# A change to a kernel

A Trainium2 kernel in raw Bass. Each change is traced through the code before it is run; then its result is given, and at the end why.

## The inputs

From the reference program:

~~~python
D_MODEL = 1024
BATCH = 1
SEQ = 256
DEPTH = 1
NSA_WIDTH = D_MODEL // 2
POOL_WIDTH = D_MODEL // 4
SGU_WIDTH = D_MODEL // 4
MIX_WIDTH = NSA_WIDTH + POOL_WIDTH + SGU_WIDTH
NSA_HEADS = 8
NSA_KV_GROUPS = 2
HEADS_PER_GROUP = NSA_HEADS // NSA_KV_GROUPS
HEAD_DIM = NSA_WIDTH // NSA_HEADS
KV_WIDTH = NSA_KV_GROUPS * HEAD_DIM
GATE_WIDTH = NSA_HEADS * 3
CMP_STRIDE = 16
CMP_LEN = 2 * CMP_STRIDE
CMP_HIDDEN = 2 * HEAD_DIM
SEL_BLOCK = 64
SEL_TOPK = 16
N_LOCAL_SEL = 2
SEL_RATIO = SEL_BLOCK // CMP_STRIDE
SEL_AGG = (1.0, 2.0, 2.0, 2.0, 1.0)
FORCE_SCORE = 1e9
WINDOW = 512
Q_BLOCK = 128
REL_BUCKETS = 32
REL_MAX_DIST = 1024
POOL_WINDOWS = (2, 4, 8, 16)
POOL_GROUPS = len(POOL_WINDOWS)
POOL_CH = POOL_WIDTH // POOL_GROUPS
SGU_GROUPS = 4
SGU_CH = SGU_WIDTH // SGU_GROUPS
SGU_CHUNK = 128
IN_WIDTHS = (NSA_WIDTH, KV_WIDTH, KV_WIDTH, KV_WIDTH, KV_WIDTH, KV_WIDTH, KV_WIDTH,
             GATE_WIDTH, POOL_WIDTH, SGU_WIDTH, SGU_WIDTH)
MEM_LEN = 256
def setup_inputs(seed=0):
    out = dict(first_inputs(seed))
    for name, value in second_inputs(seed + 1).items():
        if name != "x":
            out[name + "_2"] = value
    return out
def setup_inputs(seed=0):
    import zlib
    import numpy as np
    out = dict(_drawn_inputs(seed))
    spreads = {}
    factors = {'cmp_b1': 8.0,
     'cmp_b2': 8.0,
     'sgu_norm_b': 8.0,
     'conv_b': 6.864,
     'mlstm_head_norm_w_2': 7.432}
    for name, (base, spread) in spreads.items():
        noise = np.random.default_rng([zlib.crc32(name.encode()), seed]).standard_normal(out[name].shape)
        drawn = base * np.exp(spread * noise) if base else spread * noise
        out[name] = __import__('jax').numpy.asarray(drawn.astype(out[name].dtype))
    for name, factor in factors.items():
        out[name] = (out[name] * factor).astype(out[name].dtype)
    return out
~~~

## The kernel

This version passes the check below. Parts that the changes do not touch are left out, as marked.

~~~python
from contextlib import ExitStack
import concourse.bass as bass
from concourse import mybir
F32 = mybir.dt.float32
F32R = mybir.dt.float32r
ALU = mybir.AluOpType
ACT = mybir.ActivationFunctionType
AX = mybir.AxisListType
P = 128
S = 256
META = 16
T = META + S
D = 1024
KT = D // P
HEADS, GROUPS, HD = 8, 2, 64
# ... lines 16 to 19 left out
E_TILES = 16
# ... lines 21 to 24 left out
MASKED = -1.0e30
STRIPS = 4
# ... lines 27 to 35 stand in the diff
for _name, _n in _LAYOUT:
    CHUNK[_name] = NCHUNKS
    NCHUNKS += _n
_TILES = dict(sgu_v=1, cmp=1, vsw=1, sgu_mix=1, pool_mix=2, mv=2, mv2=2, down=8, conv_out=8, lout=2, oz=8)
TILE = {}
_t = 0
for _name, _n in _LAYOUT:
    TILE[_name] = _t
# ... lines 44 to 55 left out
NORM_X, NORM_MEM, NORM_MIX, NORM_X1, NORM_MEMOUT, NORM_X2, NORM_FFN, NORM_H0, NORM_H1, NORM_FINAL = range(10)
PRE_X, PRE_H1 = range(2)
RAW_X1, RAW_X2, RAW_H0, RAW_H1 = range(4)
ACT_MEM = 4
ACT_FFN = ACT_MEM + MEM_HEADS
ACT_CONV = ACT_FFN + FFN_TILES
# ... lines 62 to 67 stand in the diff
L_PARTS = S + S + P
L_META, L_FIRST, L_SECOND = slice(0, S), slice(S, 2 * S), slice(2 * S, L_PARTS)
META_ROWS = 96
# ... lines 71 to 74 left out
class Chain:
    def __init__(self, eng, sem):
        self.eng, self.sem, self.count = eng, sem, 0
        self.earlier = 0
    def begin_round(self, i, notes):
        self.earlier, self.body_end = notes * i, self.count + notes
    def end_rounds(self, rounds, notes):
        assert self.count == self.body_end
        self.earlier, self.count = 0, self.count + notes * (rounds - 1)
    def note(self, ins):
        ins.then_inc(self.sem, 1)
        self.count += 1
        return ins
    def wait(self):
        self.eng.wait_ge(self.sem, self.count + self.earlier)
    def link(self, ins):
        self.note(ins)
        self.wait()
def build(nc, weights, x_in, mem_in, meta_in, params, final_gain, rel_bias, onehot, out, bias_rows):
    with ExitStack() as ctx:
        def sb(name, shape, dt=F32):
            return ctx.enter_context(nc.sbuf_tensor(name, shape, dt))
        def sem(name):
            return ctx.enter_context(nc.semaphore(name))
        def psum(name, cols):
            return ctx.enter_context(nc.psum_tensor(name, [P, cols], F32))
        raw = sb("raw", [P, SLOTS, D])
        w_hi = sb("w_hi", [P, SLOTS, D], F32R)
        w_lo = sb("w_lo", [P, SLOTS, D], F32R)
# ... lines 104 to 108 left out
        AH = sb("AH", [P, E_TILES * T], F32R)
        AL = sb("AL", [P, E_TILES * T], F32R)
        cst = sb("cst", [P, NCOLS])
        ident = sb("ident", [P, P])
# ... lines 113 to 117 left out
        rstd = sb("rstd", [P, T])
# ... lines 119 to 122 left out
        small = sb("small", [P, 160])
# ... lines 124 to 126 left out
        def ar(off, *dims):
            n = 1
            for d in dims:
                n *= d
            v = AR[:, off:off + n]
            if len(dims) == 1:
                return v
            if len(dims) == 2:
                return v.rearrange("p (a b) -> p a b", a=dims[0])
            if len(dims) == 3:
                return v.rearrange("p (a b c) -> p a b c", a=dims[0], b=dims[1])
            return v.rearrange("p (a b c d) -> p a b c d", a=dims[0], b=dims[1], c=dims[2])
# ... lines 139 to 141 left out
        RF = ar(2048, 16, 2, 2, 16)
# ... lines 143 to 147 left out
        Vtok = ar(6144, 2, 2, P)
# ... lines 149 to 151 left out
        kS = ar(10496, 2, S)
# ... lines 153 to 159 stand in the diff
        KTm = ar(8448, KT, S)
# ... lines 161 to 169 left out
        t512 = ar(11552, 512)
        ch = ar(4096, S)
        SS = sb("SS", [P, T])
        pick = sb("pick", [P, STRIPS])
        final_row = ar(3584, D)
        scaled = ar(0, 2, 512)
        final = ar(1024, 2, D)
        squares = [ar(at, 512) for at in (3072, 4608, 5120, 5632)]
# ... lines 178 to 201 left out
        lk = yv.rearrange("p (a b) -> p a b", a=KT)
        lq = sqv[:, 0:2048].rearrange("p (a b) -> p a b", a=KT)
# ... lines 204 to 208 left out
        def v_meta(h, rows=slice(0, META_ROWS)):
            return mh_flat[rows, h * L_COLS:(h + 1) * L_COLS] if h < 3 else ml_flat[rows, 0:L_COLS]
        PL = mh_flat[:, 3 * L_COLS:3 * L_COLS + S + P]
        PH = ml_flat[:, L_COLS:L_COLS + L_PARTS]
# ... lines 213 to 216 left out
        PF = ar(8216, L_PARTS)
# ... lines 218 to 223 stand in the diff
        gF = ar(6960, T)
# ... lines 225 to 230 left out
        rstd_tok = small[:, 62:64]
# ... lines 232 to 238 left out
        SC = psum("scores", 1024)
        PTB = psum("turned", 1024)
        OB = [psum("outs0", 512), psum("outs1", 512)]
# ... lines 242 to 247 left out
        rf_zero, sum_ready, cmp_hidden, cmp_copied, rest_pool = (
            sem("rf_zero"), sem("sum_ready"), sem("cmp_hidden"), sem("cmp_copied"), sem("rest_pool"))
        rel_loaded = sem("rel_loaded")
        token_rstd, shifted, rf_ready, rf_hi, gate_exp, swapped = (
            sem("token_rstd"), sem("shifted"), sem("rf_ready"), sem("rf_hi"), sem("gate_exp"),
            sem("swapped"))
        bias_stored, bias_loaded, out_stored = sem("bias_stored"), sem("bias_loaded"), sem("out_stored")
        weights_loaded = [sem(f"weights_loaded{s}") for s in range(SLOTS)]
        hi_ready, lo_ready, chunk_done = sem("hi_ready"), sem("lo_ready"), sem("chunk_done")
        evacuated = [sem("evacuated0"), sem("evacuated1")]
        consts_ready = sem("consts_ready")
        sgu_masked = sem("sgu_masked")
        sq_ready, stat_ready, root_ready = sem("sq_ready"), sem("stat_ready"), sem("root_ready")
        inverted, rstd_spread = sem("inverted"), sem("rstd_spread")
        mem_sq, last_sq, mem_rstd = sem("mem_sq"), sem("last_sq"), sem("mem_rstd")
        raw_hi, raw_lo, squared_rstd, u_tapped = sem("raw_hi"), sem("raw_lo"), sem("squared_rstd"), sem("u_tapped")
# ... lines 264 to 270 left out
        cmp_in = sem("cmp_in")
        cmp_out, cmp_kv = sem("cmp_out"), sem("cmp_kv")
        pc_zero, hc_zero, vx_zero, sc_masked = sem("pc_zero"), sem("hc_zero"), sem("vx_zero"), sem("sc_masked")
        sgu_gelu, sgu_var, sgu_root, sgu_normed, sgu_mixed = (
# ... lines 275 to 281 stand in the diff
            sem("scores"), sem("max_ready"), sem("exped"), sem("probs"), sem("turned"), sem("copied"), sem("outs"))
        m_scores, m_max, m_exped, m_probs, m_turned, m_copied, m_outs = (
            sem("m_scores"), sem("m_max"), sem("m_exped"), sem("m_probs"), sem("m_turned"), sem("m_copied"), sem("m_outs"))
        f_init, f_gelu = sem("f_init"), sem("f_gelu")
# ... lines 286 to 292 stand in the diff
        l_den, l_squared, l_mean, l_root, l_scaled = (
# ... lines 294 to 299 left out
        def acc(t):
            return ACC[t % 2]
# ... lines 302 to 309 left out
        def wait_evacuated(eng, t, i=0):
            eng.wait_ge(evacuated[t % 2], t // 2 + 1 + 2 * i)
        def wait_chunk(eng, n, i=0):
            eng.wait_ge(chunk_done, n + 1 + 4 * i)
        def freed(ins, t):
            ins.then_inc(evacuated[t % 2], 1)
        def wait_y(eng, update):
            eng.wait_ge(y_ready, 7 * update + 7)
            wait_evacuated(eng, TILE[("w_out", "mo", "down")[update]] + KT - 1)
# ... lines 319 to 322 left out
        def wait_rstd(eng, e):
            eng.wait_ge(rstd_ready, (NORM_X, NORM_X1, NORM_X2, NORM_H0, NORM_H1).index(e) + 1)
# ... lines 325 to 328 left out
        def l_out(part, e):
            h, v = e // 4, e % 4
            return (VHI if part is AH else VLO)[v // 2][:, h, v % 2 * S:(v % 2 + 1) * S]
        def v_cols(w):
            return slice(w * P, (w + 1) * P) if w < 2 else slice(258 + (w - 2) * P, 258 + (w - 1) * P)
# ... lines 334 to 339 stand in the diff
            return a_lo(k) if k < 16 else ML[:, k - 16, :]
        block = ctx.enter_context(nc.Block())
        @block.sync
        def _(sp):
            def load(n, i=0):
                if n >= SLOTS:
                    sp.wait_ge(lo_ready, n - SLOTS + 1 + 4 * i)
                sp.dma_start(raw[:, n % SLOTS, :], weights[n + 4 * i]).then_inc(weights_loaded[n % SLOTS], 16)
# ... lines 348 to 375 left out
        def _(pool):
            chain = Chain(pool, pool_steps)
            def sum_squares(ready, lo):
                ready(0)
                for m in range(1, KT - 1):
                    ready(m)
                    ins = nc.gpsimd.tensor_tensor(SS[:, lo:T], SQ[:, 0, lo:T] if m == 1 else SS[:, lo:T], SQ[:, m, lo:T], ALU.add)
# ... lines 383 to 451 left out
        def _(act):
            chain = Chain(act, act_steps)
            def hi(n, i=0):
                act.wait_ge(weights_loaded[n % SLOTS], 16 * (n // SLOTS + 1) + 16 * i)
                if n >= SLOTS:
                    act.wait_ge(chunk_done, n - SLOTS + 1 + 4 * i)
                nc.scalar.activation(w_hi[:, n % SLOTS, :], raw[:, n % SLOTS, :], ACT.Copy).then_inc(hi_ready, 1)
            def ahead(n, i=0):
                if n + AHEAD < NCHUNKS:
                    hi(n + AHEAD, i)
# ... lines 462 to 497 left out
            eps_col = small[:, 158:159]
# ... lines 499 to 502 left out
            for k in range(KT):
                if k % 4 == 0:
                    act.wait_ge(x_loaded[k // 4], 16)
                nc.scalar.activation(XH[:, k, META:T], XR[:, k, META:T], ACT.Copy, scale=col("g_mix_pre", k)).then_inc(normed_hi, 1)
# ... lines 507 to 509 left out
            for k in range(0, KT, 2):
                nc.scalar.activation(SQ[:, k:k + 2, META:T], XR[:, k:k + 2, META:T], ACT.Square).then_inc(sq_ready, 2)
# ... lines 512 to 515 left out
            nc.scalar.activation(rstd_tok, OB[0][:, S:S + 2], ACT.Copy).then_inc(token_rstd, 1)
            def shift(v, name):
                wait_evacuated(act, TILE[name])
                for g in range(GROUPS):
                    nc.scalar.activation(KC2[HD:P, v, g, 0:S - 1], KC2[0:HD, v, g, 1:S], ACT.Copy).then_inc(shifted, 1)
            shift(0, "kc")
            hi(6)
            shift(1, "vc")
# ... lines 524 to 530 stand in the diff
            nc.scalar.activation(KTm[:, :, :], mem_raw, ACT.Square).then_inc(mem_sq, 1)
            hi(9)
            def swap(j, name):
                wait_evacuated(act, TILE[name])
# ... lines 535 to 540 stand in the diff
            swap(1, "kw")
            for c in range(1, 4):
                ahead(CHUNK["cmp"] + c)
            ahead(query(1)[0])
            act.wait_ge(rstd_spread, NORM_MEM + 1)
            nc.scalar.activation(rstd_m[:, 0:S], spread_mem(), ACT.Copy).then_inc(mem_rstd, 1)
            act.wait_ge(cmp_hidden, 1)
            nc.scalar.activation(hk, OB[1][:, 0:32], ACT.Gelu_apprx_tanh, bias=col("cmp_b1", 0)).then_inc(cmp_copied, 1)
            act.wait_ge(hc_zero, 1)
            for r in range(4):
                nc.scalar.activation(hc[:, :, r, 0:NCMP], OB[0][:, 0:32].rearrange("p (g c) -> p g c", g=2)[:, :, 0:NCMP],
# ... lines 552 to 562 stand in the diff
            def fill_act(h):
                if h == 0:
                    t = TILE["sgu_v"]
                    wait_chunk(act, CHUNK["sgu_v"] + 1)
# ... lines 567 to 572 left out
                    nc.scalar.activation(PcT[:, :, :], OB[0][:, 0:512].rearrange("p (g t) -> p g t", g=2),
                                         ACT.Copy).then_inc(cp_copied, 1)
                if h == GELU_HEAD:
                    wait_evacuated(act, TILE["sgu_v"])
                    chain.wait()
                    nc.scalar.activation(vg[:, :, :], vg[:, :, :], ACT.Gelu_apprx_tanh).then_inc(sgu_gelu, 1)
                if h == 2:
                    act.wait_ge(sgu_var, 1)
                    nc.scalar.activation(rs2, mv[:, :, 1], ACT.Sqrt, bias=eps_col).then_inc(sgu_root, 1)
            for h in range(HEADS):
# ... lines 583 to 586 left out
                for b in range(4):
                    lo, w = (P * b, P) if b < 2 else (S * (b - 1), S)
# ... lines 589 to 737 left out
            def conv_act(i, first=False):
# ... lines 739 to 745 left out
                nc.scalar.activation(a_hi(i, T), Fc, ACT.Copy).then_inc(act_hi, 1)
# ... lines 747 to 749 left out
            for m in range(KT):
# ... lines 751 to 754 left out
                nc.scalar.activation(XH[:, m, :], XR[:, m, :], ACT.Copy, scale=col("g_mlstm", m)).then_inc(raw_hi, 1)
# ... lines 756 to 770 stand in the diff
                    chain.link(nc.scalar.activation(ge[32:36, :], ge[32:36, :], ACT.Exp, scale=-1.0))
                    nc.scalar.activation(gl[32:36, :], ge[32:36, :], ACT.Ln, bias=ones_1[32:36, 0:1]).then_inc(g_ln, 1)
            def decay(h):
                act.wait_ge(l_scores, h + 1)
                if h == 0:
                    act.wait_ge(g_cols, 1)
                    nc.scalar.activation(em, em, ACT.Exp).then_inc(em_ready, 1)
                else:
                    act.wait_ge(l_weighted, 3 * h)
                rows = SC[:, 640:640 + S]
                nc.scalar.activation(Dl[0:META_ROWS, L_META], rows[0:META_ROWS, :], ACT.Exp,
                                     bias=acol[0:META_ROWS, 2, h:h + 1]).then_inc(l_decay, 1)
                nc.scalar.activation(Dl[:, L_FIRST], rows, ACT.Exp, bias=acol[:, 0, h:h + 1]).then_inc(l_decay, 1)
                nc.scalar.activation(Dl[:, L_SECOND], rows[:, P:S], ACT.Exp, bias=acol[:, 1, h:h + 1]).then_inc(l_decay, 1)
# ... lines 785 to 882 left out
        def _(pe):
# ... lines 884 to 889 left out
            def spread_rstd(e, w, dst=None):
                pe.wait_ge(inverted, e + 1)
                dst = spread(w) if dst is None else dst
                w //= STRIPS
                for r in range(STRIPS):
                    last = nc.tensor.matmul(dst[:, span(r, w)], pick[:, r:r + 1].to_broadcast([P, P]),
                                            root[:, 0:w], start=True, stop=True)
                last.then_inc(rstd_spread, 1)
            def stat_x(e, count, w):
                for k in range(KT):
                    if k % 2 == 0:
                        pe.wait_ge(sq_ready, KT * count + k + 2)
                    last = sum_strips(SQ[:, k, T - w:T], w, k == 0, k == KT - 1)
                last.then_inc(stat_ready, 1)
            def stat_sum(e, count, last_ready, w):
                pe.wait_ge(sum_ready, count)
                sum_strips(SS[:, T - w:T], w, True, False)
                last_ready()
                sum_strips(SQ[:, KT - 1, T - w:T], w, False, True).then_inc(stat_ready, 1)
# ... lines 909 to 927 left out
            def begin(n, t, first, i=0, depth=2):
                pe.wait_ge(lo_ready, n + 1 + 4 * i)
                if first and t >= depth:
                    pe.wait_ge(evacuated[t % 2], t // 2 - depth // 2 + 1 + 2 * i)
            def three(o, n, j, h, l, start, stop):
                s = n % SLOTS
                wh, wl = w_hi[:, s, j * P:(j + 1) * P], w_lo[:, s, j * P:(j + 1) * P]
# ... lines 935 to 937 left out
            def side_by_side(count, n, t, o, xh, xl, u):
                for c in range(count):
                    begin(n + c, t + c, True, depth=2 if c < 2 else 4)
                for k in range(KT):
                    cols = slice(k * P, (k + 1) * P)
# ... lines 943 to 948 left out
                    for c in range(count):
                        last = nc.tensor.matmul(o(c), w_hi[:, (n + c) % SLOTS, cols], xl(k), start=False, stop=(k == KT - 1))
                        if k == KT - 1:
                            last.then_inc(chunk_done, 1)
            def chunk(n, t, xh, xl, w, i=0, k0=0, nk=KT, total=KT, ready=None, order=None, between=None, o=None, depth=2):
                begin(n, t, k0 == 0, i, depth)
                o = acc(t)[:, 0:w] if o is None else o
                order = order or range(k0, k0 + nk)
                for k in order:
                    j = k - k0
                    if between and j == KT // 2:
                        between()
                    if ready:
                        ready(k)
                    last = three(o, n, j, xh(k), xl(k), k0 == 0 and k == order[0], k0 + nk == total and k == order[-1])
                last.then_inc(chunk_done, 1)
# ... lines 965 to 970 stand in the diff
                    o = (acc(t) if bank is None else bank)[:, b * S:(b + 1) * S].rearrange("p (r c) -> p r c", r=2)
                    if second and b == 1:
                        second()
                    for k in range(KT):
                        if between and b == 0 and k == KT // 2:
                            between()
                        cols = slice(k * P, (k + 1) * P)
                        wh, wl = slots(w_hi, n, cols), slots(w_lo, n, cols)
                        nc.tensor.matmul(o, xh(k)[:, b * P:(b + 1) * P], wh, start=(k == 0), stop=False)
                        nc.tensor.matmul(o, xl(k)[:, b * P:(b + 1) * P], wh, start=False, stop=False)
                        last = nc.tensor.matmul(o, xh(k)[:, b * P:(b + 1) * P], wl, start=False, stop=(k == KT - 1))
                last.then_inc(chunk_done, 2)
            def xh(k):
                return XH[:, k, META:T]
            def xl(k):
                return XL[:, k, META:T]
            def xha(k):
                return XH[:, k, :]
            def xla(k):
# ... lines 990 to 997 left out
            pe.wait_ge(consts_ready, 7)
            keep_warm(WARM_START)
            def spread_x():
                pe.wait_ge(inverted, NORM_X + 1)
                for r in range(STRIPS):
                    nc.tensor.matmul(OB[0][r % 2 * 64:r % 2 * 64 + 64, S + r // 2:S + r // 2 + 1], root[:, 0:S // STRIPS],
                                            pick[:, r:r + 1], start=True, stop=True)
# ... lines 1005 to 1017 stand in the diff
            pe.wait_ge(cmp_in, 1)
# ... lines 1019 to 1038 stand in the diff
            for g in range(GROUPS):
                for half in range(2):
                    nc.tensor.matmul(OB[0][half * HD:(half + 1) * HD, g * 16:g * 16 + NCMP], w2[:, 0:HD], hk[:, g * 16:g * 16 + NCMP],
                                     start=True, stop=True)
            for g in range(GROUPS):
                last = nc.tensor.matmul(OB[0][:, 64 + g * HD:64 + (g + 1) * HD], hc[:, g, :, :].rearrange("p a b -> p (a b)"),
# ... lines 1045 to 1051 stand in the diff
                wait_evacuated(pe, query(j)[1])
                for b in range(2):
                    o = (b * 4 + j) * 32
# ... lines 1055 to 1064 stand in the diff
                t = TILE["sgu_mix"]
# ... lines 1066 to 1082 left out
            def qk(h):
# ... lines 1084 to 1091 left out
                keys = (kT, kS)[r][:, j // 2, :]
                for b in range(2):
                    for c in range(2):
                        rows = slice(c * HD, (c + 1) * HD)
# ... lines 1096 to 1183 left out
            def raw_ready(u):
                return lambda k: pe.wait_ge(raw_lo, 8 * u + k + 1)
# ... lines 1186 to 1239 left out
            for m in range(KT):
                chunk(CHUNK["mo"] + m, TILE["mo"] + m, a_hi, a_lo, S,
                      ready=(lambda k: pe.wait_ge(act_lo, ACT_MEM + k // 2 + 1)) if m == 0 else None)
# ... lines 1243 to 1254 left out
            for m in range(KT):
                for c in range(3):
                    chunk(CHUNK["down"] + 3 * m + c, TILE["down"] + m, ffn_hi, ffn_lo, S, k0=8 * c,
                          nk=min(8, FFN_TILES - 8 * c), total=FFN_TILES,
                          ready=(lambda k: pe.wait_ge(act_lo, ACT_FFN + k + 1)) if m == 0 else None)
# ... lines 1260 to 1271 left out
            for m in range(KT):
# ... lines 1273 to 1282 stand in the diff
                    pe.wait_ge(g_rows, 3)
                    unit = ident[0:LHEADS, 0:LHEADS]
                    for b in range(2):
                        nc.tensor.transpose(OB[0][:, 4 * b:4 * b + 4], gA[0:LHEADS, META + b * P:META + (b + 1) * P], unit)
# ... lines 1287 to 1291 left out
            def l_qk(h):
                if h == 0:
                    pe.wait_ge(g_split, 1)
                    wait_evacuated(pe, TILE["lk"] + 7)
                    wait_evacuated(pe, TILE["lq"] + 7)
# ... lines 1297 to 1309 left out
            def l_pv(h):
                pe.wait_ge(l_probs, 2 * h + 2)
                for q in (1, 0):
# ... lines 1313 to 1317 left out
                    cols = slice(q * P, (q + 1) * P)
                    products = [(PH[0:META_ROWS, L_META][:, cols], v_meta(h))]
                    for b in range(q + 1):
                        c = cols if b == 0 else slice(S, S + P)
                        hi, lo = PH[:, S:L_PARTS][:, c], PL[:, c]
# ... lines 1323 to 1388 left out
            for half in range(2):
# ... lines 1390 to 1396 left out
                for c in range(8):
                    n = CHUNK["lout"] + 8 * half + c
                    pe.wait_ge(lo_ready, n + 1)
# ... lines 1400 to 1406 left out
                    last.then_inc(chunk_done, 1)
# ... lines 1408 to 1410 left out
        def _(dve):
            chain = Chain(dve, vec_steps)
            V = nc.vector
# ... lines 1414 to 1419 stand in the diff
                    lo(n + AHEAD, i)
# ... lines 1421 to 1425 left out
            def apply_norm(pre, gain, a, r, h, l, k):
# ... lines 1427 to 1430 left out
                if k >= 0 and (pre == PRE_X or k % 2 == 0):
                    dve.wait_ge(normed_hi, 8 * pre + k + 1)
                    V.tensor_tensor(l(k), SQ[:, k, a:T], h(k).bitcast(F32), ALU.subtract).then_inc(normed_lo, 1)
            def raw_rest(u, gain, a, k):
                dve.wait_ge(raw_hi, 8 * u + k + 1)
                V.scalar_tensor_tensor(out=XL[:, k, a:T], in0=XR[:, k, a:T], scalar=col(gain, k),
                                       in1=XH[:, k, a:T].bitcast(F32), op0=ALU.mult, op1=ALU.subtract).then_inc(raw_lo, 1)
            def post_norm(e, update, gain, a, first=None, between=None):
# ... lines 1439 to 1444 left out
                def scale(k, n=2):
# ... lines 1446 to 1448 left out
                def add(k, scaled, n=2):
# ... lines 1450 to 1482 left out
            for v, name in enumerate(("kc", "vc")):
                n, t = CHUNK[name], TILE[name]
                wait_chunk(dve, n)
                for g in range(GROUPS):
                    rows = slice(g * HD, (g + 1) * HD)
# ... lines 1488 to 1494 left out
            wait_evacuated(dve, TILE["kc"])
            wait_evacuated(dve, TILE["vc"])
            chain.wait()
            pos = col("cmp_pos", 0, 32).rearrange("p (a b) -> p a b", a=2)
            for v in range(2):
                dve.wait_ge(shifted, 2 * v + 2)
                for g in range(GROUPS):
                    src = KC2[:, v, g, :].rearrange("p (c l) -> p l c", l=CSTRIDE)
                    for half in range(2):
                        ks = slice(8 * half, 8 * half + 8)
                        last = V.tensor_tensor(RF[:, ks, v, g, 0:NCMP], src[:, 0:CSTRIDE:2, half:half + NCMP],
                                               pos[:, v, ks].unsqueeze(2).to_broadcast([P, 8, NCMP]), ALU.add)
                        if v + g + half < 3:
                            chain.note(last)
# ... lines 1509 to 1532 stand in the diff
                freed(V.scalar_tensor_tensor(out=qT[:, j, :], in0=acc(t)[:, 0:S], scalar=HD ** -0.5, in1=rstd[:, META:T],
                                             op0=ALU.mult, op1=ALU.mult), t)
            keep_query(0)
            invert_root(NORM_MEM, S)
            n, t = CHUNK["cmp"], TILE["cmp"]
# ... lines 1538 to 1544 stand in the diff
                    last = V.scalar_tensor_tensor(out=mem_raw[:, k, :], in0=mem_raw[:, k, :], scalar=col("g_mem_kv", k),
                                                  in1=rstd_m[:, 0:S], op0=ALU.mult, op1=ALU.mult)
# ... lines 1547 to 1557 left out
            for g in range(GROUPS):
                rows = slice(g * HD, (g + 1) * HD)
# ... lines 1560 to 1563 left out
            chain.wait()
# ... lines 1565 to 1569 left out
            chain.wait()
            last.then_inc(cmp_kv, 2)
# ... lines 1572 to 1583 stand in the diff
                dve.wait_ge(cs_ready, 1)
                dve.wait_ge(bias_loaded, 64)
# ... lines 1586 to 1590 left out
                chain.wait()
                chain.link(V.tensor_reduce(m16, sc, AX.X, ALU.max))
                chain.link(V.tensor_scalar(m16, m16, MASKED * 1e-10, None, ALU.max))
                V.tensor_tensor(sc, sc, m16.unsqueeze(2).to_broadcast([P, 16, NCMP]), ALU.subtract).then_inc(cs_shifted, 1)
# ... lines 1595 to 1876 left out
            wait_rstd(dve, NORM_H1)
            def lk_tiles(first, end):
                for m in range(first, end):
                    n, t = CHUNK["lk"] + m, TILE["lk"] + m
                    wait_chunk(dve, n)
# ... lines 1882 to 1893 stand in the diff
                freed(V.tensor_scalar(lq[:, m, :], acc(t)[:, 0:S], S ** -0.5, None, ALU.mult), t)
                ahead(n)
                if m == 1:
                    dve.wait_ge(consts_ready, 7)
# ... lines 1898 to 1900 left out
                    chain.wait()
                    for a in range(0, META_ROWS, STRIP):
                        chain.note(V.memset(absent[a:a + META, :], 0.0))
                if m == 2:
# ... lines 1905 to 1907 left out
                    chain.wait()
# ... lines 1909 to 1938 left out
            def probs_lo(h):
                dve.wait_ge(l_phi, 2 * h + 2)
                lows = slice(2 * STRIP, META_ROWS)
# ... lines 1942 to 2056 left out
def _tiles(np, w, cols):
    k = w.shape[0] // P
    return w[:, cols].reshape(k, P, len(cols)).transpose(1, 0, 2).reshape(P, -1)
def _pack_weights(np, a):
    ar = np.arange
    def lin(w):
        return [_tiles(np, w, ar(m * P, (m + 1) * P)) for m in range(w.shape[1] // P)]
    def pad(c):
        return np.concatenate([c, np.zeros((P, D - c.shape[1]), c.dtype)], axis=1)
    def narrow(w, at):
        out = np.zeros((D, P), w.dtype)
        out[:, at] = w
        return _tiles(np, out, ar(P))
    def deep(w):
        rows = [w[r:r + D] for r in range(0, w.shape[0], D)]
        return [pad(_tiles(np, r, ar(m * P, (m + 1) * P))) for m in range(KT) for r in rows]
    def wide(w):
# ... lines 2074 to 2076 left out
    q, kc, vc, ks, vs, kw, vw, gt, pin, u, v = np.split(w, np.cumsum([512] + [128] * 6 + [24, 256, 256]), axis=1)
    pairs = [ar(j * P, (j + 1) * P) for j in range(4)]
# ... lines 2079 to 2088 stand in the diff
    up = a["w_up"][0]
    for j in range(FFN_TILES):
        parts += [_tiles(np, up, ar(c, c + P)) for c in (j * P, (FFN_TILES + j) * P)]
    parts += deep(a["w_down"][0])
    cin = a["conv_in_w_2"][0]
    for e in range(E_TILES):
        for part in (1, 2, 3, 0):
# ... lines 2096 to 2102 stand in the diff
    parts += wide(a["mlstm_out_w_2"][0])
    out = np.stack(parts)
    assert out.shape == (NCHUNKS, P, D)
    return out
def _pack_params(np, a):
    def cols(v):
        return v.reshape(-1, P).T
    def rows(v):
# ... lines 2111 to 2123 left out
    sb = a["sgu_b"][0]
# ... lines 2125 to 2139 left out
    return np.concatenate([f[name] for name, _ in _COLS], axis=1)
# ... lines 2141 to 2173 left out
~~~

## The check

Each version is built for the chip and then run in the instruction-level simulator with its race detector on. The run must end, and the outputs must be finite and agree with the reference within bounds. A version can fail by a data race, a semaphore race, a deadlock, NaN or inf, wrong values, a read of memory that it has not written, or a refusal by the build. The simulator fills memory that was never written with NaN and refuses most reads of bytes that still belong to an earlier tile.

## Change 1, to the kernel above

~~~diff
--- before.py
+++ after.py
@@ -27,9 +27,9 @@
 STRIP = P // STRIPS
 SLOTS = 4
 AHEAD = SLOTS - 1
-_LAYOUT = [("kc", 1), ("vc", 1), ("vsw", 2), ("ks", 1), ("kw", 1), ("qa", 1), ("cmp", 4), ("qb", 3), ("gates", 1), ("sgu_v", 2), ("sgu_u", 2),
+_LAYOUT = [("kc", 1), ("vc", 1), ("vsw", 3), ("ks", 1), ("kw", 1), ("qa", 1), ("cmp", 4), ("qb", 3), ("sgu_v", 2), ("sgu_u", 2),
            ("pool", 2), ("mk", 8), ("sgu_mix", 0), ("pool_mix", 0), ("w_out", 8), ("mv", 4), ("mq", 8), ("mv2", 4),
-           ("mo", 8), ("up", 44), ("down", 24), ("conv_in", 64), ("conv_out", 16), ("lgates", 1), ("lk", 8),
+           ("mo", 8), ("up", 44), ("down", 24), ("conv_in", 64), ("conv_out", 16), ("lk", 8), ("lgates", 1),
            ("lq", 8), ("lv", 16), ("oz", 32), ("lout", 16)]
 CHUNK = {}
 NCHUNKS = 0
@@ -62,6 +62,8 @@
 ACT_LSTM = ACT_CONV + E_TILES
 SQ_H1, SQ_FINAL = 32, 40
 EARLY = 3
+VSW_COLS, VSW_TILES = 2 * P + 3 * HEADS, 3
+GATE_ROWS, GATE_LOW = 36, 64
 WARM, WARM_SPREAD = 4, 10
 WARM_START = 10
 L_COLS = 514
@@ -153,7 +155,6 @@
         kcmp = ar(12064, GROUPS, 2, 16)
         vcmp = ar(7472, GROUPS, HD)
         Sc = ar(7840, 2, HEADS, NCMP)
-        gT = ar(8080, S)
         gtok = ar(8336, 2, 24)
         m16 = ar(8384, 16)
         s16 = ar(8400, 16)
@@ -218,6 +219,7 @@
         Dl = ar(9880, L_PARTS)
         tz = ar(10520, 2, 512)
         lvT = ar(10520, 2, META_ROWS + S)
+        glow = ar(8720, T)
         gx = ar(6144, T)
         ge = ar(6416, T)
         gl = ar(6688, T)
@@ -275,7 +277,7 @@
             sem("sgu_gelu"), sem("sgu_var"), sem("sgu_root"), sem("sgu_normed"), sem("sgu_mixed"))
         pool_padded, pool_diff, pool_mixed = sem("pool_padded"), sem("pool_diff"), sem("pool_mixed")
         sgu_gated, mix_hi, mix_lo, kc_zero = sem("sgu_gated"), sem("mix_hi"), sem("mix_lo"), sem("kc_zero")
-        gate_turned = sem("gate_turned")
+        gate_scaled = sem("gate_scaled")
         cs_ready, cs_shifted, cs_exp, cp_ready, cp_turned, cp_copied = (
             sem("cs_ready"), sem("cs_shifted"), sem("cs_exp"), sem("cp_ready"), sem("cp_turned"), sem("cp_copied"))
         scores, max_ready, exped, probs, turned, copied, outs = (
@@ -286,7 +288,7 @@
         c_sig = sem("c_sig")
         g_raw, g_ln, g_rows, g_turned, g_cols = (
             sem("g_raw"), sem("g_ln"), sem("g_rows"), sem("g_turned"), sem("g_cols"))
-        g_split, em_ready = sem("g_split"), sem("em_ready")
+        g_split, em_ready, g_summed = sem("g_split"), sem("em_ready"), sem("g_summed")
         l_vturned, l_vhi, l_vcopied = sem("l_vturned"), sem("l_vhi"), sem("l_vcopied")
         l_scores, l_decay, l_masked, l_weighted, l_phi, l_probs, l_num = (
             sem("l_scores"), sem("l_decay"), sem("l_masked"), sem("l_weighted"), sem("l_phi"), sem("l_probs"), sem("l_num"))
@@ -334,6 +336,7 @@
         def num_acc(q, half):
             w = 258 if half == 0 else S
             return OB[half][:, 0:w] if q == 0 else PTB[:, half * 512:half * 512 + w]
+        blocks_hl = AH[:, 2048:4096].rearrange("p (j s c) -> p j s c", j=16, s=2)
         def ffn_hi(k):
             return a_hi(k) if k < 16 else MH[:, k - 16, :]
         def ffn_lo(k):
@@ -524,7 +527,7 @@
             hi(7)
             hi(8)
             act.wait_ge(rf_ready, 1)
-            nc.scalar.activation(AH[:, 2048:3072], RF[:, :, :, :, :].rearrange("p a b c d -> p (a b c d)"), ACT.Copy).then_inc(rf_hi, 1)
+            nc.scalar.activation(blocks_hl[:, :, 0, :], RF[:, :, :, :, :].rearrange("p a b c d -> p a (b c d)"), ACT.Copy).then_inc(rf_hi, 1)
             act.wait_ge(bias_vec, 1)
             nc.scalar.activation(vec[0:HEADS, :], PTB[0:HEADS, 512:1024], ACT.Copy).then_inc(bias_copied, 1)
             act.wait_ge(mem_loaded, 16)
@@ -535,6 +538,7 @@
                 for a, b in ((0, HD), (HD, 0)):
                     nc.scalar.activation(kS[a:a + HD, j, :], kT[b:b + HD, j, :], ACT.Copy).then_inc(swapped, 1)
             hi(10)
+            hi(11)
             take_root(NORM_MEM, S, loaded=True, stat=PTB)
             nc.scalar.activation(small[:, 157:158], eps_col, ACT.Gelu_apprx_tanh)
             swap(0, "ks")
@@ -552,11 +556,8 @@
                                      ACT.Gelu_apprx_tanh, bias=col("cmp_b1", 1)).then_inc(cmp_copied, 1)
             ahead(query(2)[0])
             ahead(query(3)[0])
-            n, t = CHUNK["gates"], TILE["gates"]
-            nc.scalar.activation(small[:, 156:157], eps_col, ACT.Exp)
-            ahead(n)
-            wait_evacuated(act, t)
-            nc.scalar.activation(gT[0:24, :], gT[0:24, :], ACT.Exp, scale=-1.0).then_inc(gate_exp, 1)
+            act.wait_ge(gate_scaled, 2)
+            nc.scalar.activation(gtok[:, :, :], gtok[:, :, :], ACT.Exp, scale=-1.0).then_inc(gate_exp, 1)
             def out_hi(j):
                 act.wait_ge(outs, j + 1)
                 nc.scalar.activation(a_hi(j), OB[j % 2][:, 0:S], ACT.Copy).then_inc(act_hi, 1)
@@ -756,15 +757,14 @@
                 nc.scalar.activation(SQ[:, m, :], XR[:, m, :], ACT.Square).then_inc(sq_ready, 1)
             take_root(NORM_H1, T)
             keep_rstd(NORM_H1, T)
-            n, t = CHUNK["lgates"], TILE["lgates"]
-            ahead(n)
             for m in range(KT):
                 ahead(CHUNK["lk"] + m)
                 to_hi(PRE_H1, 0, l_in(AH, 0), m)
+            ahead(CHUNK["lgates"])
             for m in range(KT):
                 ahead(CHUNK["lq"] + m)
                 if m == 0:
-                    wait_evacuated(act, TILE["lgates"])
+                    act.wait_ge(g_summed, 1)
                     nc.scalar.activation(gx[0:36, :], gx[0:36, :], ACT.Identity, bias=col("gate_b")[0:36]).then_inc(g_raw, 1)
                     act.wait_ge(g_raw, 1)
                     chain.link(nc.scalar.activation(ge[32:36, :], gx[32:36, :], ACT.Abs))
@@ -965,6 +965,19 @@
             def slots(part, n, cols):
                 a, b = sorted((n % SLOTS, (n + 1) % SLOTS))
                 return part[:, a:b + 1:b - a, cols]
+            def value_chunk(c, o, between):
+                n, t = CHUNK["vsw"] + c, TILE["vsw"]
+                begin(n, t, c == 0, depth=4)
+                for b in range(2):
+                    for k in range(VSW_TILES * c, min(VSW_TILES * (c + 1), KT)):
+                        cols = slice((k % VSW_TILES) * VSW_COLS, (k % VSW_TILES + 1) * VSW_COLS)
+                        wh, wl = w_hi[:, n % SLOTS, cols], w_lo[:, n % SLOTS, cols]
+                        nc.tensor.matmul(o[b], xh(k)[:, b * P:(b + 1) * P], wh, start=(k == 0), stop=False)
+                        nc.tensor.matmul(o[b], xl(k)[:, b * P:(b + 1) * P], wh, start=False, stop=False)
+                        last = nc.tensor.matmul(o[b], xh(k)[:, b * P:(b + 1) * P], wl, start=False, stop=(k == KT - 1))
+                    if b == 0 and between:
+                        between()
+                last.then_inc(chunk_done, 1)
             def pair_tokens(n, t, xh, xl, between=None, second=None, bank=None, depth=2):
                 begin(n + 1, t, True, depth=depth)
                 for b in range(2):
@@ -1005,13 +1018,15 @@
                 spread_rstd(NORM_X, S)
             chunk(CHUNK["kc"], TILE["kc"], xh, xl, S, ready=x_ready)
             chunk(CHUNK["vc"], TILE["vc"], xh, xl, S)
-            pair_tokens(CHUNK["vsw"], TILE["vsw"], xh, xl, lambda: stat_x(NORM_X, 0, S), spread_x, SC[:, 0:512], depth=4)
-            chunk(CHUNK["ks"], TILE["ks"], xh, xl, S, o=SC[:, 512:512 + S], depth=4)
+            for c, between in enumerate((lambda: stat_x(NORM_X, 0, S), spread_x, None)):
+                value_chunk(c, [SC[:, 512 * b:512 * b + VSW_COLS] for b in range(2)], between)
+            chunk(CHUNK["ks"], TILE["ks"], xh, xl, S, o=PTB[:, 0:S], depth=4)
             pe.wait_ge(rel_loaded, 32)
             nc.tensor.matmul(PTB[0:HEADS, 512:1024], rb[:, :], hot[0:33, :], start=True, stop=True).then_inc(bias_vec, 1)
             chunk(CHUNK["kw"], TILE["kw"], xh, xl, S, depth=4)
             chunk(*query(0), xh, xl, S, depth=4)
             pe.wait_ge(mem_sq, 1)
+            wait_evacuated(pe, TILE["ks"])
             for k in range(KT):
                 last = sum_strips(KTm[:, k, :], S, k == 0, k == KT - 1, PTB)
             last.then_inc(stat_ready, 1)
@@ -1019,20 +1034,22 @@
             for c in range(2):
                 n, t = CHUNK["cmp"] + 2 * c, TILE["cmp"]
                 begin(n + 1, t, c == 0)
-                o = acc(t)[0:64, 0:S].rearrange("p (r c) -> p r c", r=2)
+                o = acc(t)[:, 0:S].rearrange("p (r c) -> p r c", r=2)
                 for k in range(KT):
                     j, cols = KT * c + k, slice(k * P, (k + 1) * P)
-                    rows = slice(2048 + 64 * j, 2048 + 64 * (j + 1))
-                    nc.tensor.matmul(o, AH[:, rows], slots(w_hi, n, cols), start=(j == 0), stop=False)
-                    nc.tensor.matmul(o, AL[:, rows], slots(w_hi, n, cols), start=False, stop=False)
-                    last = nc.tensor.matmul(o, AH[:, rows], slots(w_lo, n, cols), start=False, stop=(j == 15))
+                    rows = AH[:, 2048 + P * j:2048 + P * (j + 1)]
+                    nc.tensor.matmul(o, rows, slots(w_hi, n, cols), start=(j == 0), stop=False)
+                    last = nc.tensor.matmul(o, rows, slots(w_lo, n, cols), start=False, stop=(j == 15))
                 last.then_inc(chunk_done, 2)
             pe.wait_ge(bias_copied, 1)
             chunk(*query(1), xh, xl, S, between=lambda: spread_rstd(NORM_MEM, S, spread_mem()))
             wait_evacuated(pe, TILE["cmp"])
             pe.wait_ge(root_ready, 1)
-            nc.tensor.transpose(OB[1][:, 0:32], ch[0:32, 0:P], ident[0:32, 0:32])
-            nc.tensor.transpose(OB[0][:, 0:32], ch[32:64, P:S], ident[32:64, 32:64]).then_inc(cmp_hidden, 1)
+            for v in range(2):
+                for low in range(2):
+                    rows = slice(64 * low + 32 * v, 64 * low + 32 * v + 32)
+                    last = nc.tensor.matmul(OB[1 - v][:, 0:32], ch[rows, v * P:(v + 1) * P], ident[rows, rows], start=(low == 0), stop=(low == 1))
+            last.then_inc(cmp_hidden, 1)
             chunk(*query(2), xh, xl, S)
             w2 = col("cmp_w2", 0, 128)
             pe.wait_ge(cmp_copied, 5)
@@ -1045,7 +1062,6 @@
                                         w2[:, HD:2 * HD], start=True, stop=True)
             last.then_inc(cmp_out, 1)
             chunk(*query(3), xh, xl, S)
-            chunk(CHUNK["gates"], TILE["gates"], xh, xl, S)
             pe.wait_ge(cmp_kv, 2)
             pe.wait_ge(mem_rstd, 1)
             for j in range(4):
@@ -1055,10 +1071,6 @@
                     last = nc.tensor.matmul(PTB[:, o:o + 32], qT[:, j, b * P:(b + 1) * P], kcmp[:, j // 2, :, :].rearrange("p h c -> p (h c)"),
                                             start=True, stop=True)
             last.then_inc(cs_ready, 1)
-            pe.wait_ge(gate_exp, 1)
-            for b in range(2):
-                last = nc.tensor.transpose(OB[1][:, b * 24:(b + 1) * 24], gT[0:24, b * P:(b + 1) * P], ident[0:24, 0:24])
-            last.then_inc(gate_turned, 1)
             def sgu_products():
                 pe.wait_ge(sgu_normed, 1)
                 pe.wait_ge(sgu_masked, 1)
@@ -1273,10 +1285,19 @@
                 for c in range(2):
                     chunk(CHUNK["conv_out"] + 2 * m + c, TILE["conv_out"] + m, lambda k: a_hi(k, T), lambda k: a_lo(k, T), T,
                           k0=8 * c, total=E_TILES, ready=(lambda k: pe.wait_ge(act_lo, ACT_CONV + k + 1)) if m == 0 else None)
-            chunk(CHUNK["lgates"], TILE["lgates"], xha, xla, T, ready=raw_ready(RAW_H1))
-            stat_sum(NORM_H1, 4, lambda: pe.wait_ge(sq_ready, SQ_H1 + KT), T)
+            def gate_chunk(n, t):
+                begin(n, t, True)
+                for k in range(KT):
+                    for x in (xha, xla):
+                        last = nc.tensor.matmul(acc(t)[:, 0:T], w_hi[:, n % SLOTS, k * P:(k + 1) * P], x(k),
+                                                start=(k == 0 and x is xha), stop=(k == KT - 1 and x is xla))
+                last.then_inc(chunk_done, 1)
             for m in range(KT):
-                chunk(CHUNK["lk"] + m, TILE["lk"] + m, xha, xla, T, between=(lambda: spread_rstd(NORM_H1, T)) if m == 0 else None)
+                chunk(CHUNK["lk"] + m, TILE["lk"] + m, xha, xla, T, ready=raw_ready(RAW_H1) if m == 0 else None,
+                      between=(lambda: spread_rstd(NORM_H1, T)) if m == 1 else None)
+                if m == 0:
+                    stat_sum(NORM_H1, 4, lambda: pe.wait_ge(sq_ready, SQ_H1 + KT), T)
+            gate_chunk(CHUNK["lgates"], TILE["lgates"])
             for m in range(KT):
                 chunk(CHUNK["lq"] + m, TILE["lq"] + m, l_in(AH, META), l_in(AL, META), S, ready=h1_ready if m == 0 else None)
                 if m == 5:
@@ -1414,6 +1435,11 @@
             def lo(n, i=0):
                 dve.wait_ge(hi_ready, n + 1 + 4 * i)
                 s = n % SLOTS
+                if isinstance(i, int) and n == CHUNK["lgates"]:
+                    wide, high = (part[:, s, :].rearrange("p (k c) -> p k c", c=P) for part in (raw, w_hi))
+                    V.tensor_tensor(high[:, :, GATE_LOW:GATE_LOW + GATE_ROWS], wide[:, :, 0:GATE_ROWS], high[:, :, 0:GATE_ROWS].bitcast(F32),
+                                    ALU.subtract).then_inc(lo_ready, 1)
+                    return
                 V.tensor_tensor(w_lo[:, s, :], raw[:, s, :], w_hi[:, s, :].bitcast(F32), ALU.subtract).then_inc(lo_ready, 1)
             def ahead(n, i=0):
                 if n + AHEAD < NCHUNKS:
@@ -1509,24 +1535,27 @@
             last.then_inc(rf_ready, 1)
             lo(7)
             dve.wait_ge(rf_hi, 1)
-            rf = RF[:, :, :, :, :].rearrange("p a b c d -> p (a b c d)")
-            V.tensor_tensor(AL[:, 2048:3072], rf, AH[:, 2048:3072].bitcast(F32), ALU.subtract).then_inc(cmp_in, 1)
+            rf = RF[:, :, :, :, :].rearrange("p a b c d -> p a (b c d)")
+            V.tensor_tensor(blocks_hl[:, :, 1, :], rf, blocks_hl[:, :, 0, :].bitcast(F32), ALU.subtract).then_inc(cmp_in, 1)
             lo(8)
             def keep_keys(j, name, src):
                 wait_chunk(dve, CHUNK[name])
                 freed(V.tensor_tensor(kT[:, j, :], src[:, 0:S], rstd[:, META:T], ALU.mult), TILE[name])
             dve.wait_ge(token_rstd, 1)
-            wait_chunk(dve, CHUNK["vsw"] + 1)
+            wait_chunk(dve, CHUNK["vsw"] + 2)
             for b in range(2):
-                last = V.tensor_scalar(Vtok[:, :, b, :], SC[:, b * S:(b + 1) * S].rearrange("p (r c) -> p r c", r=2),
+                V.tensor_scalar(gtok[:, b, :], SC[:, 512 * b + S:512 * b + VSW_COLS], rstd_tok[:, b:b + 1], None, ALU.mult).then_inc(gate_scaled, 1)
+                last = V.tensor_scalar(Vtok[:, :, b, :], SC[:, 512 * b:512 * b + S].rearrange("p (r c) -> p r c", r=2),
                                        rstd_tok[:, b:b + 1], None, ALU.mult)
                 if b == 0:
                     chain.note(last)
+            dve.wait_ge(gate_scaled, 2)
             freed(last, TILE["vsw"])
-            keep_keys(0, "ks", SC[:, 512:1024])
+            keep_keys(0, "ks", PTB)
             keep_keys(1, "kw", acc(TILE["kw"]))
             lo(9)
             lo(10)
+            lo(11)
             def keep_query(j):
                 n, t = query(j)
                 wait_chunk(dve, n)
@@ -1538,7 +1567,7 @@
             ahead(n + 1)
             ahead(n + 2)
             wait_chunk(dve, n + 3)
-            freed(V.tensor_copy(ch[0:64, :], acc(t)[0:64, 0:S]), t)
+            freed(V.tensor_copy(ch, acc(t)[:, 0:S]), t)
             ahead(n + 3)
             def normalise_mem(first, end):
                 for k in range(first, end):
@@ -1572,12 +1601,8 @@
             keep_query(3)
             ahead(query(3)[0])
             normalise_mem(3, KT).then_inc(mem_normed, 1)
-            n, t = CHUNK["gates"], TILE["gates"]
-            wait_chunk(dve, n)
-            freed(V.tensor_tensor(gT[0:24, :], acc(t)[0:24, 0:S], rstd[0:24, META:T], ALU.mult), t)
-            ahead(n)
-            dve.wait_ge(gate_turned, 1)
-            chain.link(V.tensor_scalar(gtok[:, :, :], OB[1][:, 0:48].rearrange("p (a b) -> p a b", a=2), 1.0, None, ALU.add))
+            dve.wait_ge(gate_exp, 1)
+            chain.link(V.tensor_scalar(gtok[:, :, :], gtok[:, :, :], 1.0, None, ALU.add))
             chain.link(V.reciprocal(gtok[:, :, :], gtok[:, :, :]))
             sc = Sc[:, :, :, :].rearrange("p b h c -> p (b h) c")
             def compressed_scores():
@@ -1882,12 +1907,18 @@
                     freed(V.tensor_tensor(lk[:, m, :], acc(t)[:, 0:T], rstd[:, :], ALU.mult), t)
                     apply_norm(PRE_H1, "g_mlstm", 0, rstd[:, :], l_in(AH, 0), l_in(AL, 0), m)
                     ahead(n)
-            n, t = CHUNK["lgates"], TILE["lgates"]
-            wait_chunk(dve, n)
-            freed(V.tensor_tensor(gx[0:36, :], acc(t)[0:36, 0:T], rstd[0:36, :], ALU.mult), t)
-            ahead(n)
             lk_tiles(0, KT)
             apply_norm(PRE_H1, "g_mlstm", 0, rstd[:, :], l_in(AH, 0), l_in(AL, 0), KT)
+            n, t = CHUNK["lgates"], TILE["lgates"]
+            ahead(n)
+            wait_chunk(dve, n)
+            lows = slice(GATE_LOW, GATE_LOW + GATE_ROWS)
+            chain.note(V.tensor_tensor(glow[0:GATE_ROWS, :], acc(t)[lows, 0:T], rstd[lows, :], ALU.mult))
+            last = V.tensor_tensor(gx[0:GATE_ROWS, :], acc(t)[0:GATE_ROWS, 0:T], rstd[0:GATE_ROWS, :], ALU.mult)
+            chain.wait()
+            freed(last, t)
+            wait_evacuated(dve, t)
+            V.tensor_tensor(gx[0:GATE_ROWS, :], gx[0:GATE_ROWS, :], glow[0:GATE_ROWS, :], ALU.add).then_inc(g_summed, 1)
             for m in range(KT):
                 n, t = CHUNK["lq"] + m, TILE["lq"] + m
                 wait_chunk(dve, n)
@@ -2079,10 +2110,12 @@
     keys = [np.concatenate([a[:, g * HD:(g + 1) * HD] for a in (ks, kw)], axis=1) for g in range(GROUPS)]
     def pairs_of(name, tiles):
         return [tiles[m ^ 1 if (CHUNK[name] + m - m % 2) % SLOTS == SLOTS - 1 else m] for m in range(len(tiles))]
-    parts = lin(kc) + lin(vc) + lin(vs) + lin(vw) + lin(keys[0]) + lin(keys[1])
+    values = _tiles(np, np.concatenate([vs, vw, gt], axis=1), ar(VSW_COLS)).reshape(P, KT, VSW_COLS)
+    value_chunks = [pad(values[:, k:k + VSW_TILES].reshape(P, -1)) for k in range(0, KT, VSW_TILES)]
+    parts = lin(kc) + lin(vc) + value_chunks + lin(keys[0]) + lin(keys[1])
     hidden = [_tiles(np, a["cmp_w1"][0, kv].reshape(2048, P)[r:r + D], ar(P)) for r in (0, D) for kv in range(2)]
     queries = [_tiles(np, q, p) for p in pairs]
-    parts += queries[0:1] + pairs_of("cmp", hidden) + queries[1:4] + [narrow(gt, ar(24))] + pairs_of("sgu_v", lin(v)) + lin(u) + lin(pin)
+    parts += queries[0:1] + pairs_of("cmp", hidden) + queries[1:4] + pairs_of("sgu_v", lin(v)) + lin(u) + lin(pin)
     mv = lin(a["w_mv"][0])
     parts += lin(a["w_mk"][0]) + lin(a["w_out"][0]) + pairs_of("mv", mv[0:4]) + lin(a["w_mq"][0]) + pairs_of("mv2", mv[4:8])
     parts += lin(a["w_mo"][0])
@@ -2096,7 +2129,7 @@
             parts.append(_tiles(np, cin, ar(part * 2048 + e * P, part * 2048 + (e + 1) * P)))
     parts += deep(a["conv_out_w_2"][0])
     lq, lk, lv, lo, lz, lg = np.split(a["mlstm_in_w_2"][0], [1024, 2048, 4096, 6144, 8192], axis=1)
-    parts += [narrow(lg, np.concatenate([ar(4), ar(32, 36)]))] + lin(lk) + lin(lq) + lin(lv)
+    parts += lin(lk) + [narrow(lg, np.concatenate([ar(4), ar(32, 36)]))] + lin(lq) + lin(lv)
     o, z = wide(lo), wide(lz)
     for h in range(LHEADS):
         parts += o[4 * h:4 * h + 4] + z[4 * h:4 * h + 4]
~~~

### Trace

1. Hunks in order.
   - Layout: vsw takes 3 chunks, gates is dropped, lgates moves behind lk.
   - VSW_COLS=280, VSW_TILES=3, GATE_ROWS=36, GATE_LOW=64.
   - gT is removed; glow=ar(8720,272) is added.
   - gate_turned becomes gate_scaled; g_summed is new.
   - blocks_hl is a view of AH 2048:4096.
   - ACT: rf copy into blocks_hl, hi(11), gate exp on gtok, the lgates prefetch moved.
   - PE: value_chunk into both SC banks, ks into PTB, cmp with 128 stationary columns, a summing matmul into OB, gate_chunk, stat_sum after lk 0.
   - DVE: a special lo for lgates, gtok scaling, the full ch copy, glow plus gx.
   - Packing follows the new layout.

2. Chunk numbers. Old: vsw 2-3, ks 4, kw 5, qa 6, cmp 7-10, qb 11-13, gates 14, sgu_v 15. New: vsw 2-4, ks 5, kw 6, qa 7, cmp 8-11, qb 12-14, sgu_v 15. With C the old lgates number, lk is now C..C+7, lgates C+8, and lq stays at C+9. The packing has the same order. The cmp pairs sit in slots (0,1) and (2,3), so `pairs_of` does not swap them and `slots` steps by 1. Value packing is 3×280=840 columns, then 840, then 560, padded to 1024. The numbering agrees.

3. Is every hi and lo issued once and in order? ACT: hi(9), hi(10), hi(11), then `ahead(CHUNK["cmp"] + c)` gives 12, 13, 14, and queries 1 to 3 give 15, 16, 17; the removed gates call used to give 17. DVE: lo(9), lo(10), lo(11), then 12, 13, 14, and 15 to 17 with the queries. hi(11) needs chunk_done 8, meaning qa, which needs only lo(7). For the gates, ACT runs C+3..C+10 inside the lk loop, C+11 from `ahead(CHUNK["lgates"])`, then C+12. DVE does the same, and asks for C+11 before waiting on chunk C+8; hi(C+11) needs only chunk C+7. No cycle.

4. Tiles. kc 0, vc 1, vsw 2, ks 3, kw 4, qa 5, cmp 6, qb 7-9, sgu_v 10. cmp waits evacuated[0]>=3 (kc, vsw, kw), query 1 waits evacuated[1]>=3 (vc, ks, qa). From sgu_v on the parity flips, but the printed waits and `acc(t)` are computed from t. lk moves from L+1 to L-1, the same parity. Any hard-coded parity would be in omitted lines.

5. value_chunk. Bank b holds 280 fp32, 1120 of 2048 bytes. Chunk 2 does k 0-2, chunk 3 does k 3-5, chunk 4 does k 6-7; `start=(k == 0)` opens each bank once and stop falls at k=7. stat_x runs between the halves of chunk 2, and spread_x writes OB[0] in chunk 3. The default destinations of sum_strips and spread are not printed. DVE waits `CHUNK["vsw"] + 2`, so it reads SC after the last matmul, while PE goes on to PTB. A bank conflict with ks is avoided by that move.

6. Could ks in PTB bank 0 collide? The bias product goes to PTB 512:1024, the other bank, which ACT reads. `wait_evacuated(pe, TILE["ks"])` asks evacuated[1]>=2, met by vc and then ks, before sum_strips writes PTB. DVE reaches keep_keys after chunk 5 without needing that write. Closed.

7. gtok. DVE writes both halves, each incrementing gate_scaled; ACT waits 2, applies exp in place, increments gate_exp; DVE waits 1, then `chain.link` orders the add and reciprocal. Columns 256:280 are gt, scaled by `rstd_tok[:, b:b+1]`, the token layout the old transpose gave. The second Vtok instruction carries the vsw release, and `dve.wait_ge(gate_scaled, 2)` orders the SC gate reads before later DVE releases. gtok occupies 8336..8384 earlier than before; among printed users, KTm starts at 8448 and Sc ends at 8080. Other views are left out.

8. Waits lost with the gates block: PE no longer waits gate_exp. The compressed-score products still wait cmp_kv, mem_rstd and each query's evacuation. OB[1] no longer has a gate transpose to protect, and cmp_copied 5 covers the hidden reads.

9. cmp. RF flattens as j×64, so block j is [hi 64 | lo 64] at 2048+128j; j=15 ends at 4096, inside AH's 4352. ACT writes s=0 under rf_hi, DVE s=1 under cmp_in, PE waits cmp_in. Output partitions 0:64 hold the hi rows and 64:128 the lo rows; the copy `V.tensor_copy(ch, ...)` now covers all 128. The sum takes rows 0 and 64 for v=0, 32 and 96 for v=1, with matching ident blocks, into OB[1] and OB[0], as the old transposes did. Values agree.

10. Are those two accumulating matmuls safe? For v=0, rows 0:32 and 64:96 are different row tiles writing one bank back to back. The Trainium skill's PSUM page says different row tiles cannot access one PSUM bank at the same time, and that software must keep them apart. No wait stands between them. That is a real hazard on silicon. The tensor-engine page has matmuls start and complete in program order, so by issue order the accumulation comes out as hi then lo. Whether the check flags this overlap within one engine is not decided by the printed lines. The suspicion stays open.

11. lgates lo. raw columns 0:36 minus w_hi 0:36 are written to w_hi columns 64:100, which hold zeros from packing; `wait_ge(hi_ready)` precedes it and lo_ready releases PE and the load. gate_chunk reads only w_hi, with xha and xla, opening at k=0 and closing at k=7 with xla. Rows 0:36 and 64:100 are the two parts; w_lo of that slot is not read. XH and XL are ordered by raw_ready in lk 0.

12. DVE gates. `glow[0:GATE_ROWS]` takes PSUM and rstd operands both starting at partition 64, 36 rows; each has one PSUM input. chain.wait covers glow; `wait_evacuated(dve, t)` covers gx, since the release sits on that instruction. The add then increments g_summed, which ACT waits. glow 8720..8992 overlaps PF 8216..8856, but PF belongs to the probability stage, after the gates are used.

13. stat_sum after lk 0 and spread in lk 1: lk 0's evacuation needs rstd, and lk 1 needs only the older tile of its parity. lk 2 is the first to wait on lk 0, after the spread. No deadlock.

14. Forecast. No certain fault follows. The riskiest new access is the pair of row-tile matmuls into one OB bank, which only in-order completion on TensorE covers; next are hidden AR and AH overlaps and the default spread bank. `wait_evacuated(pe, TILE["ks"])` closes the main new PSUM hazard. A pass is the likelier result, with a bank conflict as the chief alternative.

Verdict before the run: it passes the check (chance of passing: 71 in 100).

### Result

The version failed with a data race.

~~~text
PsumBankConflict: PSUM bank conflict (core 0): PE WRITE(outs1) and the earlier PE WRITE(outs1) both use PSUM bank 7, partitions 0-31, and nothing orders them: the earlier instruction is PE instruction #312 and engine PE is only synchronized with PE instructions through #283. PSUM collision: two Tensor Engine matmuls from different row tiles (stationary operands at SBUF partitions 0 and 64, tiling mode 32x128) write the same PSUM bank quadrant (partitions 0-127 and 0-127) without ordering. The PE array runs different row tiles of one tiling mode concurrently; on trn2 this is NRT error 1004 (PSUM_COLLISION) at 4 or more fp32 columns per matmul and silently wrong sums at 1-2 columns.
Prior Instruction I-2262 :  PE Matmult wait:S[root_ready]>=1 out=[dt.float32@outs1_set:[[512, 128], [1, 32]]] in=[dt.float32@ident_set:[[128, 32], [1, 32]], dt.float32@AR_set+4096:[[12200, 32], [1, 128]]] start_tensor_calc=True stop_tensor_calc=False tile_size=(32, 128) tile_position=(0, 0) 
Current Instruction I-2263 :  PE Matmult out=[dt.float32@outs1_set:[[512, 128], [1, 32]]] in=[dt.float32@ident_set+8256:[[128, 32], [1, 32]], dt.float32@AR_set+784896:[[12200, 32], [1, 128]]] start_tensor_calc=False stop_tensor_calc=True tile_size=(32, 128) tile_position=(64, 0) 
~~~

## Trying a fix

Step 10 found this: I-2262 and I-2263 are its v=0 pair, SBUF partitions 0 and 64, both writing outs1, bank 7. The v=1 pair repeats it in outs0. A repair must give each pair one row tile; full-height operands do so without a wait.

~~~diff
--- before.py
+++ after.py
@@ -1048,6 +1048,6 @@
             for v in range(2):
                 for low in range(2):
-                    rows = slice(64 * low + 32 * v, 64 * low + 32 * v + 32)
-                    last = nc.tensor.matmul(OB[1 - v][:, 0:32], ch[rows, v * P:(v + 1) * P], ident[rows, rows], start=(low == 0), stop=(low == 1))
+                    picked = slice(64 * low + 32 * v, 64 * low + 32 * v + 32)
+                    last = nc.tensor.matmul(OB[1 - v][:, 0:32], ch[:, v * P:(v + 1) * P], ident[:, picked], start=(low == 0), stop=(low == 1))
             last.then_inc(cmp_hidden, 1)
             chunk(*query(2), xh, xl, S)
~~~

Every operand now spans 128 partitions, so both pairs use the whole array and queue order suffices. `ident[:, picked]` selects the same 32 rows; the others meet zeros, and `V.tensor_copy(ch, acc(t)[:, 0:S])` fills them with finite products. Counts and space are unchanged. The remaining risk is a fault hidden later, in the moved gate chunks or an overlap with left-out views; a pass is more likely. Chance of passing: 76 in 100.

The patched version passed the check.

The run confirms that full-height operands clear the conflict on both banks; the patched version was not run on a chip. The patch cures the fault and keeps the accumulation. "A repair must give each pair one row tile" is too strict: a wait on the first matmul's completion would also order the writes. That "the others meet zeros" leans on the left-out filling of `ident`.

## Why change 1 failed

The rule is in the Trainium skill's PSUM page: different row tiles may not write one bank quadrant at once, and software must order them. Before the change two row tiles were also used, `ch[0:32, 0:P]` and `ch[32:64, P:S]`, but they went to `OB[1]` and `OB[0]`, separate banks. A chip would be harmed: that page measured error 1004 from 4 fp32 columns up, and 32 are written here.

The trace in hindsight. Step 10 is the one that went wrong. It found the exact pair, stated the right rule, noted "No wait stands between them", and called it "a real hazard on silicon". It then set completion order against that rule, "the accumulation comes out as hi then lo", and left open whether the check objects. Completion in program order does not keep two matmuls from writing at the same time: the row-tiling part of the Trainium skill's tensor-engine page has different row tiles run concurrently, with starts about 4 ns apart.

The check runs with a race detector and fails a version for a data race, so a pair that nothing orders should have decided the verdict. Step 14 repeats the mistake with "No certain fault follows" and "only in-order completion on TensorE covers". Its claim that `wait_evacuated(pe, TILE["ks"])` "closes the main new PSUM hazard" is wrong too: that wait protects only the reuse of PTB, and the pair in `OB[1]` stayed open. The slices, the shared bank and the lack of a wait are all printed and hold on every schedule.

To carry over. When two matmuls from different row tiles of one tiling mode write the same quadrant of one PSUM bank, accumulating or not, check that a wait or an explicit drain separates them, or give them one row tile or separate banks; in-order completion on TensorE does not stop row tiles from colliding.
